# A change to a kernel

A Trainium2 kernel in raw Bass. Each change is traced through the code before it is run; then its result is given, and at the end why.

## The inputs

From the reference program:

~~~python
D_MODEL = 1024
BATCH = 1
SEQ = 512
DEPTH = 2
CHUNK = 64
HEAD_DIM = 64
ROPE_THETA = 10000.0
EPS = 1e-6
NEG_INF = -1e30
A_Q_HEADS = 8
A_KV_HEADS = 2
A_WINDOW = 128
A_WIN_CHUNKS = A_WINDOW // CHUNK
B_HEADS = 8
B_PREV_CHUNKS = 8
B_MAX_REL = 128
C_HEADS = 8
C_V_DIM = 2 * HEAD_DIM
Q_BLOCK = 128
A_Q = A_Q_HEADS * HEAD_DIM
A_KV = A_KV_HEADS * HEAD_DIM
A_W = A_Q
B_W = B_HEADS * HEAD_DIM
EVEN_IN = A_Q + 2 * A_KV + A_W + 4 * B_W
EVEN_MIX = A_W + B_W
C_QK = C_HEADS * 2 * HEAD_DIM
C_W = C_HEADS * C_V_DIM
ODD_IN = 2 * C_QK + 2 * C_W
N_EVEN = (DEPTH + 1) // 2
N_ODD = DEPTH // 2
EVEN_SIZES = (A_Q, A_KV, A_KV, A_W, B_W, B_W, B_W, B_W)
N_A_LAYERS = DEPTH // 2
N_B_LAYERS = DEPTH - N_A_LAYERS
DN_ALPHA = (2 * DEPTH) ** 0.25
DN_BETA = (8 * DEPTH) ** -0.25
SSD_EXPAND = 2
SSD_D_INNER = SSD_EXPAND * D_MODEL
SSD_HEAD_DIM = 64
SSD_N_HEADS = SSD_D_INNER // SSD_HEAD_DIM
SSD_N_GROUPS = 8
SSD_HEADS_PER_GROUP = SSD_N_HEADS // SSD_N_GROUPS
SSD_D_STATE = 128
def setup_inputs(seed=0):
    out = dict(first_inputs(seed))
    for name, value in second_inputs(seed + 1).items():
        if name != "x":
            out[name + "_2"] = value
    return out
def setup_inputs(seed=0):
    import zlib
    import numpy as np
    out = dict(_drawn_inputs(seed))
    spreads = {}
    factors = {'ev_norm': 8.0,
     'ev_a_q_norm': 8.0,
     'ev_a_k_norm': 8.0,
     'ev_a_sinks': 8.0,
     'ev_b_q_norm': 8.0,
     'ev_b_k_norm': 8.0,
     'od_norm': 3.398,
     'od_q_norm': 6.374,
     'od_k_norm': 6.62,
     'od_lambda_k1': 3.255,
     'od_lambda_k2': 5.13,
     'od_subln': 7.354,
     'ssd_conv_b_2': 50.256,
     'ssd_D_2': 27.32,
     'ssd_norm_g_2': 25.755,
     'kv_norm_g_2': 8.0,
     'kv_up_k_2': 2.795,
     'q_norm_g_2': 8.0,
     'ffn_conv_b_2': 6.657}
    for name, (base, spread) in spreads.items():
        noise = np.random.default_rng([zlib.crc32(name.encode()), seed]).standard_normal(out[name].shape)
        drawn = base * np.exp(spread * noise) if base else spread * noise
        out[name] = __import__('jax').numpy.asarray(drawn.astype(out[name].dtype))
    for name, factor in factors.items():
        out[name] = (out[name] * factor).astype(out[name].dtype)
    return out
~~~

## The kernel

This version passes the check below. Parts that the changes do not touch are left out, as marked.

~~~python
import math
from contextlib import ExitStack
from dataclasses import dataclass, field
import concourse.bass as bass
from concourse import mybir
import numpy as np
F32 = mybir.dt.float32
F32R = mybir.dt.float32r
I32 = mybir.dt.int32
ACT = mybir.ActivationFunctionType
ALU = mybir.AluOpType
AX = mybir.AxisListType
# ... lines 13 to 16 left out
NSTAGE = 3
NWR = 3
C_ID, C_ONE, C_BLK, C_PERM, C_TRI, C_CAUS = 0, 128, 256, 384, 512, 640
C_INV, C_E6, C_E5, C_SGN, C_E5S, C_L20 = range(768, 774)
C_SEL, C_COS, C_SIN = 774, 808, 1320
# ... lines 22 to 35 left out
for _n, _c in B_SIZES:
    B_OFF[_n] = _o
    _o += _c
B_N = _o
def cols(ap, k, n=128):
    return ap[:, k * n:(k + 1) * n]
# ... lines 42 to 68 stand in the diff
           "y_d": 746, "gnrm": 746, "mask": 112, "bias_s": 285, "bias_m": 112, "neg_sink": 101, "neg_g": 101,
           "sink_mn": 159, "sink_x": 159, "sums": 168, "rec": 177, "rec2": 152, "mix_c": 160, "sub_e": 160,
           "sub_a": 160, "lam_m": 216, "lam_r": 220, "lam_d": 160, "lam_o": 154, "sub_g": 142, "xs": 418, "seg": 343,
           "st0": 189, "st": 285, "dt_b": 292, "dt_o": 292, "dta": 292, "cum_n": 291, "wend_a": 291, "wend_m": 294,
           "rot": 430, "zero": 485, "w_lo": 2396, "cen": 749, "ln_cen": 749, "ln_mul": 749, "res_al": 749, "res_add": 749}
PE_DEEP, DMA_DEEP, HOP, OVERLAP = 165, 2200, 36, 90
# ... lines 75 to 77 left out
        self.ap, self.freed, self.idle = ap, [], True
class Use:
    def __init__(self, slot):
        self.slot, self.ap, self.freed, self.ready = slot, slot.ap, slot.freed, []
        slot.freed, slot.idle = [], False
    def release(self, *ends):
        self.slot.freed, self.slot.idle = list(ends), True
# ... lines 85 to 87 left out
    def release(self, *ends):
        self.ends += ends
        self.left -= 1
        if not self.left:
            self.use.release(*self.ends)
# ... lines 93 to 97 left out
def ring(aps, freed=()):
    out = Ring([Slot(a) for a in aps])
    for s in out.slots:
        s.freed = list(freed)
    return out
@dataclass
class Weight:
# ... lines 105 to 107 left out
    loaded: tuple = None
# ... lines 109 to 119 left out
    def over(self, k, step, i=None):
# ... lines 121 to 129 left out
    step: object = None
    ready: float = 0.0
class Plan:
    def __init__(self, mem, T, weights):
        self.mem, self.T = mem, T
        self.steps = {n: [] for n in STEPS}
# ... lines 136 to 142 stand in the diff
        self.slots = slots = [Slot(a) for a in mem["psum"]]
        self.pj, self.aux, self.sb = Ring(slots[0:2]), Ring([slots[2], slots[5]]), Ring(slots[3:5])
        self.at, self.ob = Ring(slots[3:6]), Ring(slots[6:8])
        self.pj3, self.ob3 = Ring(slots[0:3]), Ring(slots[5:8])
        self.tmp, self.long = ring(mem["tmp"]), ring(mem["long"])
        c = mem["const"]
# ... lines 149 to 155 left out
    def when(self, o):
# ... lines 157 to 164 left out
        if isinstance(o, Weight):
            return self.when([o.loaded, o.hi, o.lo])
        return 0.0
    def ready(self, kind, o):
        if kind in ("mm", "mm_half", "mm_tok"):
            x, kk = (o[4], o[5]) if kind == "mm_tok" else (o[3], o[4])
            done = x.half[o[5]] if kind == "mm_half" else x.t
            return max(self.when([done[kk]]), self.when(o[1]), self.when(o[0].bank.freed))
        return self.when(list(o)) + HOP
    def length(self, kind, o):
        n = o[-1] if o and isinstance(o[-1], int) else 0
        if kind == "score":
            return sum(max(n / 2.4, 100) + 14 for _ in o[1])
        if kind == "flip":
            return 109 * n
        if kind == "pv":
# ... lines 181 to 183 left out
        if kind in ("exp", "flip_a", "head_hi", "u_in"):
            return (353 if kind == "exp" else 205) + 0.82 * n
        if kind in ("mn", "flip_d", "add_b", "mix_d", "head_lo", "down_lo"):
            return 160 + 1.04 * n
        whole = LENGTHS.get(kind, LENGTH[ENGINE[kind]])
        return whole if n != 256 else whole / 2 if kind == "ones" else 170 + (whole - 170) / 2
    def put(self, kind, *o):
        name = ENGINE[kind]
        self.steps[name].append((kind, o))
        self.place[kind].append(len(self.steps[name]))
        step = (kind, len(self.place[kind]))
        t = max(self.idle[name], self.ready(kind, o)) + self.length(kind, o)
        self.idle[name] = t - (OVERLAP if name in ("act", "dve") else 0)
        self.ends[step] = t + (PE_DEEP if name == "pe" else DMA_DEEP if kind in DMA else 0)
        return step
# ... lines 199 to 202 left out
    def start(self, rank, gen, last=False):
        task = Task(rank, gen, last)
        at = next((i for i, t in enumerate(self.tasks) if t.rank > rank), len(self.tasks))
        self.tasks.insert(at, task)
        try:
            self.forward(task)
        except StopIteration:
            self.tasks.remove(task)
    def run(self, *gens):
        for rank, gen in gens:
            self.start(rank, gen)
        while any(not (t.last and gens) for t in self.tasks):
# ... lines 215 to 230 left out
            if split is not None and (best is None or split < at):
                self.split_weight(self.nsplit)
# ... lines 233 to 236 left out
            try:
                self.forward(best, self.put(*best.step))
            except StopIteration:
                self.tasks.remove(best)
    def take(self, ring):
        return Use(min((s for s in ring.slots if s.idle), key=lambda s: self.when(s.freed)))
    def taken(self, ring):
        while not ring.free():
            yield ring.free
        return self.take(ring)
    def fence(self):
        return [(k, sum(1 for q, _ in self.steps[n] if q == k)) for n in ("pe", "act", "dve", "pool")
                for k in [q for q, _ in self.steps[n] if q != "table"][-1:]]
    def load(self, m):
        src = self.weights[m]
        n = src.shape[1] if len(src.shape) == 2 else src.shape[1] * src.shape[2]
        w = Weight(m, src, n)
        self.w.append(w)
        over = [self.w[m - NSTAGE].hi, self.w[m - NSTAGE].lo] if m >= NSTAGE else self.xload[0] if m else []
        w.loaded = self.put(f"w_in{m % NSTAGE}", w, over)
    def next_split(self):
        m = self.nsplit
        if m >= len(self.weights) or (m >= NWR and not self.w[m - NWR].over):
            return None
        used = self.when(self.w[m - NWR].used) if m >= NWR else 0.0
        loaded = self.when(self.w[m].loaded) if m < len(self.w) else 0.0
        return max(used, loaded, self.idle["act"])
    def split_weight(self, m):
        for d in range(self.nload, min(m + NSTAGE, len(self.weights))):
            self.load(d)
            self.nload = d + 1
        w = self.w[m]
        over = [self.w[m - NWR].used] if m >= NWR else []
        w.hi = self.put("w_hi", w, over)
        w.lo = self.put("w_lo", w)
        self.nsplit = m + 1
        for d in range(self.nload, min(m + 1 + NSTAGE, len(self.weights))):
            self.load(d)
            self.nload = d + 1
# ... lines 276 to 280 left out
    def weight(self, src):
        n = self.ask(src)
        while self.nsplit <= n:
            yield lambda: self.nsplit > n
        return self.w[n]
    def proj_g(self, x, srcs):
        u = Unit((yield from self.taken(self.pj)))
        k0, total = 0, sum(s.shape[1] for s in srcs)
        for src in srcs:
            w = yield from self.weight(src)
            for k in range(src.shape[1]):
# ... lines 292 to 294 left out
                u.done = w.used = yield ("mm", u, w, k, x, kk, kk == 0, kk == total - 1)
# ... lines 296 to 298 left out
    def proj_wide_g(self, x, srcs, banks=None):
# ... lines 300 to 302 left out
        for part in range(len(parts)):
            for i, s in enumerate(srcs):
# ... lines 305 to 307 left out
                for k in range(k0, k0 + s[part].shape[1]):
                    while x.t[k] is None:
                        yield lambda: x.t[k] is not None
                    us[i].done = w.used = yield ("mm", us[i], w, k - k0, x, k, k == 0, False)
# ... lines 312 to 316 left out
        while len(at) < len(srcs) or min(at) < total:
# ... lines 318 to 326 left out
            us[i].done = ws[i].used = yield ("mm", us[i], ws[i], at[i] - k0, x, at[i], at[i] == 0, at[i] == total - 1)
# ... lines 328 to 330 left out
    def proj_border_g(self, x, srcs, done):
        banks = Ring(self.pj.slots + ([] if len(self.pj.slots) > 2 else [self.slots[7]]))
        ns, us, at, total = [self.ask(s) for s in srcs], [], [], srcs[0].shape[1]
        def more():
            return len(us) < len(ns) and self.nsplit > ns[len(us)] and banks.free()
# ... lines 336 to 338 left out
        while len(us) < len(ns) or any(a != [total, total] for a in at):
# ... lines 340 to 348 left out
            us[j].done = w.used = yield ("mm_half", us[j], w, k, x, k, i, k == 0, k == total - 1)
# ... lines 350 to 353 left out
    def proj_halves_g(self, x, srcs, done):
        ws = []
        for i in range(2):
            for j, parts in enumerate(srcs):
                u = Unit((yield from self.taken(self.pj)))
                kk, total = 0, sum(s.shape[1] for s in parts)
                for n, s in enumerate(parts):
# ... lines 361 to 363 left out
                    for k in range(s.shape[1]):
                        u.done = w.used = yield ("mm_half", u, w, k, x, kk, i, kk == 0, kk == total - 1)
# ... lines 366 to 368 left out
    def proj_tok_g(self, x, srcs, us):
        k0, total = 0, sum(s.shape[1] for s in srcs)
        for src in srcs:
            w = yield from self.weight(src)
            n = src.shape[2]
            for k in range(src.shape[1]):
# ... lines 375 to 377 left out
                for b in range(4):
                    us[b].done = w.used = yield ("mm_tok", us[b], w, k, n, x, kk, b, kk == 0, kk == total - 1)
            w.over = True
            k0 += src.shape[1]
    def split_g(self, src, hi, lo, ready, freed, n=512):
        a = yield ("split_hi", src, hi, ready, freed, n)
        return (yield ("split_lo", src, hi, lo, a, n))
# ... lines 385 to 387 left out
    def rms_g(self, bank, summed, srcs, toks, gain, x, freed, i=None):
# ... lines 389 to 396 left out
        for k in range(len(srcs) + 2):
            if k < len(srcs):
                v = yield from self.taken(self.tmp)
                v.ready = [(yield ("nrm", v.ap[:, cs], v.freed, srcs[k], gain(k), root, t, toks[k], n))]
# ... lines 401 to 408 left out
    def halves_g(self, src, ready, dst, parts, freed=()):
# ... lines 410 to 414 left out
        dst.ready = ends
# ... lines 416 to 431 left out
        dst.ready = his + twice + ends
# ... lines 433 to 436 left out
    def qk_prep_g(self, u, gain, rope, key, pool, done):
        s = yield from self.taken(self.tmp)
        a = yield ("qsq", s, u)
        st = yield from self.taken(self.aux)
        r = yield from self.taken(self.tmp)
        t = yield ("blk", st, s, a)
# ... lines 443 to 446 left out
        b = yield ("qk_n", g, u, gain, r, tr)
        u.bank.release(b)
        r.release(b)
        g.ready = [b]
        if rope:
            g = yield from self.rope_g(g)
        dst = yield from self.taken(pool)
        g.release(*(yield from (self.split_q_g if key == "q" else self.split_k_g)(g.ap, g.ready, dst)))
        done(dst)
# ... lines 456 to 469 stand in the diff
    def flip_g(self, blocks, n, ready, pts):
        pt = yield from self.taken(pts)
        tb = yield from self.taken(self.aux)
        t = yield ("flip", tb, blocks, ready, n)
        on = "flip_a" if self.idle["act"] < self.idle["dve"] else "flip_d"
        pt.ready = [(yield (on, pt, tb, t, 128 * n))]
        tb.release(pt.ready[0])
        return pt, t
class LayerNorm:
    def __init__(self, P, gain, bias, x=None):
        self.P, self.res, self.gain, self.bias, self.x = P, P.mem["res"], gain, bias, x
        self.kept = [[] for _ in range(8)]
        self.tok, self.c, self.after, self.squares, self.acc, self.freed = {}, {}, {}, [], None, None
    def center(self, k):
        P, x = self.P, self.res[:, k, :]
# ... lines 485 to 487 left out
        s.ready = [(yield ("csq", s.ap, s.freed, x, self.c[k], 512))]
        self.after[k] = list(s.ready)
# ... lines 490 to 508 left out
    def add(self, k, tok):
        P, res = self.P, self.res
# ... lines 511 to 518 left out
        if k == 3:
            self.pivot = yield from P.taken(Ring(P.slots[3:4]))
            self.p_used = []
            t = yield ("ones", self.pivot.ap, self.pivot.freed, self.first.ap, self.first.ready, True, True, 512)
# ... lines 523 to 530 left out
        P = self.P
# ... lines 532 to 540 left out
    def half(self, i, toks):
        P, res, cs = self.P, self.res, HALF[i]
        part = lambda b: b.ap[:, cs]
        acc, shift, pivot, d = part(self.acc), part(self.shift), part(self.pivot), part(self.d)
        acc_t, shift_t, c, after = list(self.acc_t), list(self.shift_t), dict(self.c), {}
# ... lines 546 to 561 left out
        tm = yield ("ones", part(mean), mean.freed, shift, shift_t, True, True, 256)
        self.shift.release(tm)
        ts = yield ("ones", part(sq), sq.freed, acc, acc_t, True, True, 256)
# ... lines 565 to 591 left out
    def store(self, i, j):
        if j % 2:
            self.P.put("out", i, j - 1, [kept[-1] for kept in self.kept[j - 1:j + 1]])
class SquareNorm:
    def __init__(self, P, gain, x):
        self.P, self.res, self.gain, self.x, self.acc, self.freed = P, P.mem["res"], gain, x, None, None
        self.toks = [None] * 8
    def add(self, k, tok):
        P = self.P
        self.toks[k] = tok
        s = yield from P.taken(P.tmp)
        s.ready = [(yield ("sq", s.ap, s.freed, self.res[:, k, :], tok, 512))]
# ... lines 604 to 613 left out
    def half(self, i, toks):
        P, cs = self.P, HALF[i]
# ... lines 616 to 626 left out
        t = yield ("ones", part(bank), bank.freed, acc, acc_t, True, True, 256)
# ... lines 628 to 631 left out
        self.P, self.res, self.x, self.freed = P, P.mem["res"], x, freed
# ... lines 633 to 645 left out
def outputs(P, y, srcs, evac, norm, third=lambda: [], wide=3, halves=1, begin=None):
# ... lines 647 to 669 left out
        norm.freed = P.fence()
# ... lines 671 to 676 left out
    yield from P.proj_halves_g(y, [srcs(j) for j in range(k0, 8)], lambda i, j, u: P.start(2, post_half(i, j, u)))
# ... lines 678 to 685 left out
class Gates:
    def __init__(self, P, sg, over):
        self.P, self.sg, self.over = P, sg, over
        self.raw, self.t, self.early = {}, [None] * 8, 0
        self.beside = {5: [4], 6: [5], 7: [6, 7]}
    def first(self, j, u):
        if not self.early:
            self.P.put("table", "silu_and_others", [])
# ... lines 694 to 696 left out
        if None not in self.t[0:4]:
            self.P.put("table", "natural_log_exp_and_others", [])
    def bring(self, j, u):
        self.raw[j] = yield ("gate_in", self.sg[:, j, :], u, self.over)
        u.bank.release(self.raw[j])
        if j % 2:
            P = self.P
            P.put("table", "silu_and_others", [])
            for i in (j - 1, j):
                self.t[i] = P.put("gate_s", self.sg[:, i, :], self.raw[i])
            P.put("table", "natural_log_exp_and_others", [])
class Halves:
    def __init__(self, P, n):
        self.P, self.n, self.small = P, n, n <= 256
    def banks(self):
        P, n = self.P, self.n
# ... lines 713 to 730 left out
    def freed(self, uses):
        return [u.freed for u in uses]
def even_layer(P, norm):
# ... lines 734 to 737 left out
    for _, _, l0, l1 in mem["kz"]:
        P.zeroed = [P.put("zero", z) for z in (l0[64:128, :], l1[0:64, :])]
    P.put("table", "natural_log_exp_and_others", [])
    x = Acts(H, L, 8)
    gates = Gates(P, mem["e_sg"], [])
    def first_norm(i):
# ... lines 744 to 755 left out
        bank = yield from P.taken(P.aux)
        t = yield ("ones", bank.ap[:, cs], bank.freed, acc.ap[:, cs], [t, P.pload], True, True, 256)
# ... lines 758 to 763 left out
    qs, ks = ring(mem["qz"]), ring(mem["kz"])
    rl, pr, pts = ring(mem["small"]), ring(mem["pr"]), ring(mem["e_pt"])
    got = {}
    negsink = lambda fb: mem["bro"][:, B_OFF["sink"] + fb:B_OFF["sink"] + fb + 5:4]
    def bias():
        for n in ("a_qn", "b_qn"):
            tgain.append((yield ("neg_g", P.V(n), P.pload)))
        for h in range(8):
            t = yield ("bias_s", bt[:, h, :], P.B("t256", h), P.bload)
            tb.append((yield ("bias_m", bt[0:64, h, 192:256], t)))
            if h == 0:
                tneg.append((yield ("neg_sink", P.B("sink", 0, 8), P.later)))
# ... lines 776 to 781 left out
    def va_post(u):
# ... lines 783 to 785 left out
        bank = yield from P.taken(P.aux)
        t = yield ("va_t", bank, vf, t)
        vf.release(t)
        tv.append((yield ("va_out", va, bank, t)))
        bank.release(tv[-1])
    def vb_post(b, u):
        t = yield ("v_in", vb[:, b, :], u, [])
        u.bank.release(t)
        tv.append(t)
    def stream():
        yield from P.proj_border_g(x, [w[j] for j in range(3)], lambda j, u: P.start(4, gates.first(j, u)))
# ... lines 797 to 807 left out
        for fb in range(1, 8):
# ... lines 809 to 813 left out
            for j in gates.beside.get(fb, ()):
                u = yield from P.proj_g(x, [w[j]])
                P.start(5, gates.bring(j, u))
        rt.extend((yield from outputs(P, y, lambda j: [T["e_out"][j]], evac, norm, third, halves=2)))
    def finish(fb, ob, mn, sm, ends):
# ... lines 819 to 830 left out
        f = yield ("feat", ob, o, t)
# ... lines 832 to 839 left out
    def back(fb, i, kb0, halves, tiles, ob, mn, sm, ends):
        nb = halves.n // 128
        for hs in ([(0, 1)] if halves.small else [(0,), (1,)]):
# ... lines 843 to 848 left out
            for at, hh in enumerate(hs):
                vs = [va[:, kb0 + b, hh * 64:hh * 64 + 64] if fb < 4 else
                      vb[:, kb0 + b, (2 * fb - 8 + hh) * 64:(2 * fb - 7 + hh) * 64] for b in range(nb)]
                t = yield ("pv", ob, (2 * i + hh) * 64, 64, [pt.ready, tv],
# ... lines 853 to 857 left out
    def attend():
        while len(tv) < 5 or len(tb) < 8:
            yield lambda: len(tv) == 5 and len(tb) == 8
        for fb in range(8):
# ... lines 862 to 868 left out
            for i in range(4):
# ... lines 870 to 874 left out
                for hh in range(2):
                    t.append((yield ("score", g.s[:, hh, :], [(q.ap[hh], k.ap[hh]), (q.ap[hh], k.ap[2 + hh])], i, kb0,
# ... lines 877 to 912 left out
def odd_layer(P, x, rt, parts, freed, over):
# ... lines 914 to 922 left out
    for j in range(2):
        lq, lk = (mem["lqk"][:, 128 * j + o:128 * j + o + 64] for o in (0, 64))
        t = P.put("lam_m", lq, lk, P.lload)
        t = P.put("lam_r", lam[:, j:j + 1], lq, t)
        tl.append(P.put("lam_e", lam[:, j:j + 1], t))
    t = P.put("lam_d", lam, tl)
    tlam = P.put("lam_o", lam, t)
    tsub = P.put("sub_g", P.V("subln"), P.pload)
    tgain = P.put("neg_g", P.V("od_qn"), P.pload)
    qs, ks, rl, rs, pr, pts = (ring(mem[n], over) for n in ("qz", "kz", "small", "r8", "o_pr", "o_pt"))
# ... lines 933 to 940 left out
    def v_post(b, half, u):
        t = yield ("v_in", v[:, b, half * 512:(half + 1) * 512], u, over)
        u.bank.release(t)
        tv.append(t)
    def stream():
        yield from P.proj_border_g(x, [w[j] for j in range(3)], lambda j, u: P.start(4, gates.first(j, u)))
# ... lines 947 to 956 left out
        for h in range(1, 8):
            yield from prep(h, 8 + h, "od_qn", "q", qs)
            u = yield from prep(h, 16 + h, "od_kn", "k", ks)
            for j in gates.beside.get(h, ()):
                u = yield from P.proj_g(x, [w[j]])
                P.start(5, gates.bring(j, u))
        freed.append(u.done)
        yield from outputs(P, y, lambda j: [T["o_out"][j]], evac, parts, third)
    def finish(h, ob, mn, sm, rr, to):
# ... lines 966 to 980 left out
        f = yield ("feat", ob, o, [t2, ends])
# ... lines 982 to 989 left out
    def back(h, i, g, ready, ob, mn, sm, rr, to):
# ... lines 991 to 993 left out
        t = yield ("pv", ob, i * 128, 128, [pt.ready, tv], [cols(pt.ap, b) for b in range(nb)],
# ... lines 995 to 999 left out
    def attend():
        while len(tv) < 8:
            yield lambda: len(tv) == 8
        for h in range(8):
# ... lines 1004 to 1009 left out
            for i in range(4):
# ... lines 1011 to 1014 left out
                for a in range(2):
                    t.append((yield ("score", g.s[:, a, :], [(q.ap[a], k.ap[a]), (q.ap[a], k.ap[2 + a])], i, 0,
# ... lines 1017 to 1051 left out
def ssd(P, x, norm, over):
# ... lines 1053 to 1055 left out
    pj2, P.pj = P.pj, P.pj3
    tmps = P.tmp
    spare = tmps.slots[2:]
    P.tmp = Ring(tmps.slots[0:2])
# ... lines 1060 to 1062 left out
    def steps(u):
# ... lines 1064 to 1067 left out
        t = yield ("dt_t", bank, s1, t)
# ... lines 1069 to 1079 left out
    def decay():
        cb = yield from P.taken(P.at)
        t = yield ("cumsum", cb, dta, dec["dta"])
# ... lines 1083 to 1094 left out
    xr, zr = ring(mem["s_xbc"], old), ring(mem["s_z"], old)
    one = {n: ring([mem[n]], old) for n in ("s_bt", "s_xdt", "s_xw", "s_st", "s_u")}
    one["s_cbm"] = ring([blocks(spare[0].ap, 128)], old)
    seg, ec = ring([s.ap for s in spare[1:4]], old), ring([s.ap for s in spare[4:7]], old)
# ... lines 1099 to 1110 left out
    def zsilu(G):
        G.gate_t += [P.put("zsilu", G.z.ap[:, j, :], G.z_t[j]) for j in range(2)]
    def last_gates():
        while 7 not in got or None in got[7].z_t:
            yield lambda: 7 in got and None not in got[7].z_t
        P.put("table", "silu_and_others", [])
        zsilu(got[7])
        P.put("table", "natural_log_exp_and_others", [])
    def scan(g):
# ... lines 1120 to 1124 left out
        P.put("table", "silu_and_others", [])
        x_t = [P.put("xsilu", X[:, j, :], G.x_t[j]) for j in (2, 3, 0, 1)]
        if g:
            zsilu(got[g - 1])
        P.put("table", "natural_log_exp_and_others", [])
# ... lines 1130 to 1134 left out
        t = yield ("bc_t", tb, X, x_t)
# ... lines 1136 to 1220 left out
    def group_norm(g, y2):
# ... lines 1222 to 1229 left out
        t = yield ("ones", bank.ap, bank.freed, ss[0].ap, [t], True, True, 512)
# ... lines 1231 to 1280 left out
    P.pj = pj2
def ffn(P, layer, x, kept, norm, over):
# ... lines 1283 to 1286 left out
    pj2, P.pj = P.pj, Ring([P.slots[i] for i in (0, 1, 7, 3)])
    at, halves, gated = y.t, {}, []
    wc = lambda tap, c: P.V("fw", (layer * 3 + tap) * 44 + c)
    def post(c, u):
# ... lines 1291 to 1296 left out
        if c == j:
            if not gated:
                P.put("table", "silu_and_others", [])
            t = yield ("fsilu", a, t)
            gated.append(t)
            if len(gated) == 22:
                P.put("table", "natural_log_exp_and_others", [])
        a.ready = [t]
# ... lines 1305 to 1322 left out
        yield from outputs(P, y, down, evac, norm, wide=1)
    evac = lambda j, u, cs: ("res_al", res[:, j, cs], u, cs, [kept[j], x.t[j]])
    P.run((8, stream()))
    P.pj = pj2
def rotation(P):
    ti, tp, tf = (yield from P.taken(P.tmp)), (yield from P.taken(P.tmp)), (yield from P.taken(P.tmp))
    pi32, ang, kf = ti.ap.bitcast(I32), tp.ap, tf.ap
    ld = P.put("pos_in", pi32, ti.freed)
# ... lines 1331 to 1336 left out
    for off, quarter in ((C_SIN, 0.0), (C_COS, 0.25)):
        dst = P.c(off, 512)
        t = yield ("rot", "turns", kf, ang, quarter, [tang, tf.freed, P.rope_used] + tabs)
# ... lines 1340 to 1350 left out
    t1 = yield ("sine", P.c(C_SIN, 512), tabs)
    t2 = yield ("sine", P.c(C_COS, 512), tabs)
    t1 = yield ("rot", "times", P.c(C_SIN, 512), P.c(C_SIN, 512), P.c(C_SGN, 1), [t1])
    P.rope_ready = [t1, t2]
def mla(P, x, kept, norm, over):
# ... lines 1356 to 1363 left out
        dst.ready = [(yield ("lat", dst, u, over))]
        u.bank.release(*dst.ready)
    def latent(us, gain, c, freed):
        bank = yield from P.taken(P.aux)
        for k, u in enumerate(us):
# ... lines 1369 to 1372 left out
            t = yield ("ones", bank.ap, bank.freed, s.ap, q, k == 0, k == len(us) - 1, 512)
            s.release(t)
        yield from P.rms_g(bank, t, [u.ap for u in us], [u.ready for u in us], lambda k: P.V(gain, k), c, freed)
    v = mem["m_v"]
    tv = []
    def v_post(b, half, u):
        t = yield ("v_in" if b % 2 else "v_a", v[:, b, half * 512:(half + 1) * 512], u, over)
# ... lines 1380 to 1388 left out
    kr.freed = [over]
# ... lines 1390 to 1392 left out
    def k_turn():
        while not g.ready:
            yield lambda: g.ready
        turned = yield from P.rope_g(g)
        turned.release(*(yield from P.split_one_g(turned.ap, turned.ready, kr)))
# ... lines 1398 to 1408 left out
        q.ready = [t]
        u.bank.release(t)
        got["q"][h] = q
    def r_post(h, u):
        c = yield from P.taken(P.tmp)
        c.ready = [(yield ("q_in", c, u, -scale))]
        u.bank.release(c.ready[0])
        turned = yield from P.rope_g(c)
        r = yield from P.taken(rings["m_qr"])
        r0, r1 = r.ap
        turned.release(*(yield from P.halves_g(turned.ap, turned.ready, r, [(up, r0[up, :], r0[down, :]),
                                                                           (down, r1[down, :], r1[up, :])])))
        got["r"][h // 2] = r
    def stream():
# ... lines 1423 to 1430 left out
        for n in ("m_qn", "m_kn", "m_qr", "small", "m_p", "m_pt"):
            rings[n] = ring(mem[n], [over, u.done])
# ... lines 1433 to 1449 left out
    def finish(h, ob, mn, sm, to):
# ... lines 1451 to 1455 left out
        f = yield ("feat", ob, o, t)
# ... lines 1457 to 1459 left out
    def back(h, i, p, n, e, ob, mn, sm, to):
# ... lines 1461 to 1463 left out
        t = yield ("pv", ob, i * 128, 128, [pt.ready, tv], [cols(pt.ap, b) for b in range(nb)],
# ... lines 1465 to 1469 left out
    def attend():
        for h in range(8):
# ... lines 1472 to 1479 left out
            for i in range(4):
# ... lines 1481 to 1483 left out
                t = yield ("score", S, [(qh, kh), (ql, kh), (qh, kl), (qrot, krh), (qrot, krl)], i, 0, s.freed,
# ... lines 1485 to 1505 left out
def order(mem, T, weights):
    P = Plan(mem, T, weights)
    P.pload = [P.put("const_in"), P.put("vec_in")]
    P.xload = ([], [])
    for i in range(2):
        for k in range(2):
            t = P.put(f"x_in{2 * i + k}", i, k)
            P.xload[i].extend([t] * 4)
        if i == 0:
            for m in range(min(NSTAGE, len(weights))):
                P.load(m)
                P.nload = m + 1
    P.later = [P.put("bro_in"), P.put("table_in")]
    P.rope_ready = P.later
    P.lload = [P.put("lqk_in")]
    P.bload = [P.put("bias_in"), P.later]
# ... lines 1522 to 1525 left out
    x2, freed = acts(), []
# ... lines 1527 to 1540 left out
class Lane:
    def __init__(self, e, P, S):
        self.e, self.P, self.S, self.seen = e, P, S, {}
    def wait_ge(self, step):
        if isinstance(step, list):
            for s in step:
                self.wait_ge(s)
        elif step is not None:
# ... lines 1549 to 1555 stand in the diff
def pe_program(e, P, S):
    pe = Lane(e, P, S)
    ident, ones = P.c(C_ID), P.c(C_ONE)
    for kind, o in P.steps["pe"]:
        if kind == "mm":
            u, w, k, x, kk, first, last = o
# ... lines 1562 to 1569 left out
            e.matmul(u.bank.ap, lo, x.h[:, kk, :], start=False, stop=last).then_inc(S["mm"], 1)
        elif kind == "mm_half":
# ... lines 1572 to 1581 left out
            e.matmul(out, lo, x.h[:, kk, part], start=False, stop=last,
                     skip_group_check=True).then_inc(S["mm_half"], 1)
        elif kind == "mm_tok":
# ... lines 1585 to 1594 left out
            e.matmul(out, x.l[:, kk, toks], hi, start=False, stop=last).then_inc(S["mm_tok"], 1)
        elif kind == "ones":
            out, freed, x, ready, first, last, n = o
            if first:
                pe.wait_ge(freed)
            pe.wait_ge(ready)
            e.matmul(out, ones, x, start=first, stop=last, skip_group_check=True).then_inc(S["ones"], 1)
        elif kind == "blk":
            st, s, squared = o
# ... lines 1604 to 1614 stand in the diff
            pe.wait_ge(ready)
            for j, (q, k) in enumerate(passes):
                t = e.matmul(out, q[:, i * 128:i * 128 + 128], k[:, kb0 * 128:kb0 * 128 + n], start=(j == 0),
                             stop=(j == len(passes) - 1))
            t.then_inc(S["score"], 1)
        elif kind == "flip":
# ... lines 1621 to 1625 left out
            t.then_inc(S["flip"], 1)
        elif kind == "pv":
# ... lines 1628 to 1633 left out
            t.then_inc(S["pv"], 1)
        elif kind == "feat":
# ... lines 1636 to 1639 left out
            t.then_inc(S["feat"], 1)
        elif kind == "va_t":
# ... lines 1642 to 1646 left out
            t.then_inc(S["va_t"], 1)
        elif kind == "dt_t":
# ... lines 1649 to 1654 left out
            t.then_inc(S["dt_t"], 1)
        elif kind == "cumsum":
# ... lines 1657 to 1661 left out
            e.matmul(cb.ap[:, 128:256], ones, flat, start=True, stop=True).then_inc(S["cumsum"], 1)
        elif kind == "bc_t":
# ... lines 1664 to 1668 left out
            t.then_inc(S["bc_t"], 1)
# ... lines 1670 to 1722 left out
def act_program(e, P, S):
# ... lines 1724 to 1726 left out
    for kind, o in P.steps["act"]:
        if kind == "table":
# ... lines 1729 to 1731 left out
        elif kind == "w_hi":
            w, over = o
            act.wait_ge(w.loaded)
            act.wait_ge(over)
            e.activation(P.mem["wh"][w.m % NWR][:, 0:w.n], P.mem["stage"][w.m % NSTAGE][:, 0:w.n],
# ... lines 1737 to 1868 left out
        elif kind == "a_exp":
            alog, loaded = o
            act.wait_ge(loaded)
# ... lines 1872 to 1943 left out
def dve_program(e, P, S):
    dve = Lane(e, P, S)
    for kind, o in P.steps["dve"]:
        if kind == "nrm":
# ... lines 1948 to 1951 left out
            e.scalar_tensor_tensor(x, src, gain, r, ALU.mult, ALU.mult).then_inc(S["nrm"], 1)
        elif kind == "split_lo":
            src, hi, lo, rounded, n = o
            dve.wait_ge(rounded)
            e.tensor_tensor(lo, src, hi.bitcast(F32), ALU.subtract).then_inc(S["split_lo"], 1)
        elif kind == "v_in":
# ... lines 1958 to 1960 left out
            e.tensor_copy(dst, u.bank.ap).then_inc(S["v_in"], 1)
        elif kind == "va_out":
            va, bank, ready = o
            dve.wait_ge(ready)
            e.tensor_copy(va, blocks(bank.ap, 128)).then_inc(S["va_out"], 1)
        elif kind == "bias_s":
            bt, far, loaded = o
            dve.wait_ge(loaded)
            e.tensor_scalar(bt, bt, far, -1.0, ALU.subtract, ALU.mult).then_inc(S["bias_s"], 1)
        elif kind == "bias_m":
            bt, scaled = o
            dve.wait_ge(scaled)
            e.memset(bt, FAR).then_inc(S["bias_m"], 1)
        elif kind == "neg_sink":
            sink, loaded = o
            dve.wait_ge(loaded)
            e.tensor_scalar(sink, sink, -1.0, None, ALU.mult).then_inc(S["neg_sink"], 1)
        elif kind == "neg_g":
            gain, loaded = o
            dve.wait_ge(loaded)
            e.tensor_scalar(gain, gain, -0.125, None, ALU.mult).then_inc(S["neg_g"], 1)
        elif kind == "qk_n":
            dst, u, (gain, gain_ready), r, rooted = o
            dve.wait_ge(gain_ready)
            dve.wait_ge(rooted)
# ... lines 1986 to 1997 stand in the diff
            dve.wait_ge(cos_part)
            e.tensor_tensor(dst.ap, dst.ap, x.ap, ALU.add).then_inc(S["rope_add"], 1)
        elif kind == "mask":
            s, scored = o
            dve.wait_ge(scored)
# ... lines 2003 to 2037 left out
        elif kind == "o_n":
# ... lines 2039 to 2041 left out
            e.tensor_tensor(blocks(out.ap, n), blocks(ob.ap, n),
                            r.unsqueeze(2).to_broadcast([128, 512 // n, n]), ALU.mult).then_inc(S["o_n"], 1)
        elif kind == "y_g":
            y, ob, gain, gate, turned, ready = o
            dve.wait_ge(turned)
            dve.wait_ge(ready)
            dve.freed(y)
            if gain is None:
                e.tensor_tensor(y.ap, ob.ap, gate, ALU.mult).then_inc(S["y_g"], 1)
            else:
                e.scalar_tensor_tensor(y.ap, ob.ap, gain, gate, ALU.mult, ALU.mult).then_inc(S["y_g"], 1)
# ... lines 2053 to 2062 left out
        elif kind == "lam_m":
            lq, lk, loaded = o
            dve.wait_ge(loaded)
            e.tensor_tensor(lq, lq, lk, ALU.mult).then_inc(S["lam_m"], 1)
# ... lines 2067 to 2078 left out
        elif kind == "sub_g":
            gain, loaded = o
            dve.wait_ge(loaded)
            e.tensor_scalar(gain, gain, 1.0 - LAMBDA_INIT, None, ALU.mult).then_inc(S["sub_g"], 1)
        elif kind == "sub_e":
            out, total, eps, ready = o
            dve.wait_ge(ready)
            e.scalar_tensor_tensor(out, total, eps, total, ALU.mult, ALU.mult).then_inc(S["sub_e"], 1)
# ... lines 2087 to 2094 left out
        elif kind == "mix_c":
            c, total, lam, inverted = o
            dve.wait_ge(inverted)
            e.scalar_tensor_tensor(c, total, c, lam[:, 3:4], ALU.mult, ALU.mult).then_inc(S["mix_c"], 1)
        elif kind == "mix_d":
            p, p2, c, ready, n = o
            dve.wait_ge(ready)
            e.scalar_tensor_tensor(p, p2, c, p, ALU.mult, ALU.add).then_inc(S["mix_d"], 1)
        elif kind == "tap":
            v, u, weight, sh, ready = o
            dve.wait_ge(ready)
            e.scalar_tensor_tensor(v[:, sh:], u.bank.ap[:, 0:SEQ - sh], weight, v[:, sh:], ALU.mult,
                                   ALU.add).then_inc(S["tap"], 1)
        elif kind == "xs":
            dst, at, tb, hh, scale, turned, scale_ready = o
            dve.wait_ge(turned)
# ... lines 2111 to 2113 left out
            e.tensor_tensor(dst.ap[:, :, at * 64:(at + 1) * 64], src[:, :, hh, :],
                            scale.unsqueeze(2).to_broadcast([128, 4, 64]), ALU.mult).then_inc(S["xs"], 1)
        elif kind == "cbm":
# ... lines 2117 to 2119 left out
            e.tensor_tensor(cbm.ap, blocks(bank.ap, 128), P.c(C_TRI).unsqueeze(1).to_broadcast([128, 4, 128]),
                            ALU.mult).then_inc(S["cbm"], 1)
# ... lines 2122 to 2127 left out
        elif kind == "seg_m":
# ... lines 2129 to 2131 left out
            e.tensor_tensor(sg.ap, sg.ap, cbm.ap.rearrange("p a b -> p (a b)"), ALU.mult).then_inc(S["seg_m"], 1)
# ... lines 2133 to 2137 left out
        elif kind == "st":
# ... lines 2139 to 2142 left out
            e.scalar_tensor_tensor(st.ap[:, at(c)], st.ap[:, at(c - 1)], cc.ap[:, c * 128 + 127:c * 128 + 128],
                                   us.ap[:, at(c)], ALU.mult, ALU.add).then_inc(S["st"], 1)
        elif kind == "cc_m":
# ... lines 2146 to 2149 left out
            e.tensor_tensor(cc.ap, cc.ap, X[:, 3, :], ALU.mult).then_inc(S["cc_m"], 1)
        elif kind == "y_d":
# ... lines 2152 to 2155 left out
            e.scalar_tensor_tensor(yg.ap, x, skip, yb.ap, ALU.mult, ALU.add).then_inc(S["y_d"], 1)
        elif kind == "y_z":
# ... lines 2158 to 2160 left out
            e.tensor_tensor(yg.ap, yg.ap, z, ALU.mult).then_inc(S["y_z"], 1)
# ... lines 2162 to 2166 left out
        elif kind == "gnrm":
# ... lines 2168 to 2170 left out
            e.scalar_tensor_tensor(yg, yg, gain, r, ALU.mult, ALU.mult).then_inc(S["gnrm"], 1)
# ... lines 2172 to 2185 left out
        elif kind == "dta":
# ... lines 2187 to 2189 left out
            e.scalar_tensor_tensor(dta, dt, -1.0, P.B("alog", 0, 32).unsqueeze(1).to_broadcast([128, 4, 32]),
                                   ALU.mult, ALU.mult).then_inc(S["dta"], 1)
        elif kind == "cum_n":
            cum, cb, summed = o
            dve.wait_ge(summed)
            e.tensor_scalar(cum.rearrange("p a b -> p (a b)"), cb.ap[:, 0:128], -1.0, None,
                            ALU.mult).then_inc(S["cum_n"], 1)
# ... lines 2197 to 2205 left out
        elif kind == "wend_m":
# ... lines 2207 to 2209 left out
            e.tensor_tensor(flat(wend), flat(wend), flat(dt), ALU.mult).then_inc(S["wend_m"], 1)
# ... lines 2211 to 2214 left out
        elif kind == "res_al":
# ... lines 2216 to 2218 left out
            e.scalar_tensor_tensor(res, res, ALPHA, u.bank.ap[:, part], ALU.mult, ALU.add).then_inc(S["res_al"], 1)
        elif kind == "var":
# ... lines 2221 to 2223 left out
            e.scalar_tensor_tensor(d, sq, 1.0 / 1024, d, ALU.mult, ALU.subtract).then_inc(S["var"], 1)
        elif kind == "ln_cen":
# ... lines 2226 to 2229 left out
            e.scalar_tensor_tensor(x, mean, -1.0 / 1024, x, ALU.mult, ALU.add).then_inc(S["ln_cen"], 1)
        elif kind == "ln_mul":
# ... lines 2232 to 2234 left out
            e.tensor_tensor(x, x, r, ALU.mult).then_inc(S["ln_mul"], 1)
# ... lines 2236 to 2239 left out
        elif kind == "cen":
# ... lines 2241 to 2244 left out
            e.scalar_tensor_tensor(x, pivot, -1.0 / 512, x, ALU.mult, ALU.add).then_inc(S["cen"], 1)
# ... lines 2246 to 2257 left out
        elif kind == "ftap":
            a, u, weight, sh, ready = o
            dve.wait_ge(ready)
            e.scalar_tensor_tensor(a.ap[:, sh:], u.bank.ap[:, 0:SEQ - sh], weight, a.ap[:, sh:], ALU.mult,
                                   ALU.add).then_inc(S["ftap"], 1)
        elif kind == "fmul":
# ... lines 2264 to 2266 left out
            e.tensor_tensor(a, a, b, ALU.mult).then_inc(S["fmul"], 1)
# ... lines 2268 to 2274 left out
        elif kind == "down_lo":
            src, hi, lo, rounded, scale, n = o
            dve.wait_ge(rounded)
            e.scalar_tensor_tensor(lo, src, scale, hi.bitcast(F32), ALU.mult, ALU.subtract).then_inc(S["down_lo"], 1)
        elif kind == "rot":
# ... lines 2280 to 2283 left out
            elif what == "times":
                e.tensor_scalar(out, args[0], args[1], None, ALU.mult).then_inc(S["rot"], 1)
            elif what == "turns":
                e.tensor_scalar(out, args[0], 1.0 / (2 * math.pi), args[1], ALU.mult, ALU.add).then_inc(S["rot"], 1)
            elif what == "less":
                e.scalar_tensor_tensor(out, args[0], args[1], args[2], ALU.mult, ALU.add).then_inc(S["rot"], 1)
# ... lines 2290 to 2293 left out
def pool_program(e, P, S):
    pool = Lane(e, P, S)
    for kind, o in P.steps["pool"]:
        if kind == "w_lo":
            w, = o
            pool.wait_ge(w.hi)
            e.tensor_tensor(P.mem["wl"][w.m % NWR][:, 0:w.n], P.mem["stage"][w.m % NSTAGE][:, 0:w.n],
                            P.mem["wh"][w.m % NWR][:, 0:w.n].bitcast(F32), ALU.subtract).then_inc(S["w_lo"], 1)
        elif kind == "rope_c":
            dst, g, ready, table = o
            pool.wait_ge(ready)
# ... lines 2305 to 2310 stand in the diff
    for kind, o in P.steps["sp"]:
        if kind[:4] == "w_in":
            w, over = o
            dst = mem["stage"][w.m % NSTAGE][:, 0:w.n]
            if len(w.src.shape) == 3:
                dst = dst.rearrange("p (a b) -> p a b", a=w.src.shape[1])
            sp.wait_ge(over)
# ... lines 2318 to 2321 left out
            e.dma_start(mem["res"][:, part[0], part[1]], T["x"][:, part[0], part[1]]).then_inc(S[kind], 16)
        elif kind == "bro_in":
            e.dma_start(mem["bro"], T["bro"]).then_inc(S["bro_in"], 16)
        elif kind == "table_in":
            e.dma_start(mem["const"][:, C_COS:C_N], T["const"][:, C_COS:C_N]).then_inc(S["table_in"], 16)
        elif kind == "bias_in":
# ... lines 2328 to 2333 stand in the diff
            e.dma_start(dst, T["pos"]).then_inc(S["pos_in"], 16)
        elif kind == "out":
            i, k, kept = o
            sp.wait_ge(kept)
            e.dma_start(P.out[:, k:k + 2, HALF[i]], mem["res"][:, k:k + 2, HALF[i]]).then_inc(S["out"], 16)
    sp.wait_ge(("out", 8))
def build(nc, T, out):
    with ExitStack() as ctx:
        sem = lambda n: ctx.enter_context(nc.semaphore(n))
        S = {kind: sem("s_" + kind) for kind in ENGINE if kind != "table"}
# ... lines 2344 to 2364 left out
        mem["stage"] = [at(f"st{i}", o + i * 4 * K, [128, 1024]) for i in range(NSTAGE)]
        o += NSTAGE * 4 * K
        mem["const"] = at("const", o, [128, C_N])
        mem["s_ct"] = at("s_ct", o + 4 * C_SIN, [128, 512], F32R)
# ... lines 2369 to 2429 left out
        P = order(mem, T, order(mem, T, []).seen)
        P.out = out
# ... lines 2432 to 2447 left out
def constants():
# ... lines 2449 to 2453 left out
    c[:, C_PERM:C_PERM + 128] = (p[:, None] == (p ^ 32)[None, :])
# ... lines 2455 to 2460 left out
    c[:, C_SIN:C_SIN + 512] = np.sin(ang) * sign[:, None]
# ... lines 2462 to 2540 left out
~~~

## The check

Each version is built for the chip and then run in the instruction-level simulator with its race detector on. The run must end, and the outputs must be finite and agree with the reference within bounds. A version can fail by a data race, a semaphore race, a deadlock, NaN or inf, wrong values, a read of memory that it has not written, or a refusal by the build. The simulator fills memory that was never written with NaN and refuses most reads of bytes that still belong to an earlier tile.

## Change 1, to the kernel above

~~~diff
--- before.py
+++ after.py
@@ -42,27 +42,27 @@
 def blocks(ap, n):
     return ap.rearrange("p (a b) -> p a b", b=n)
 STEPS = {
-    "pe": ("mm", "mm_half", "mm_tok", "ones", "blk", "perm", "score", "flip", "pv", "feat", "va_t", "dt_t", "cumsum",
+    "pe": ("mm", "mm_half", "mm_tok", "ones", "blk", "score", "flip", "pv", "feat", "va_t", "dt_t", "cumsum",
            "bc_t", "x_t", "cb", "u_mm", "cum_t", "cum_b", "y_mm"),
     "act": ("w_hi", "table", "sq", "ln", "rs", "split_hi", "gate", "va_in", "qsq", "exp", "sink", "flip_a",
             "sub_sq", "lam_e", "conv0", "z_in", "xsilu", "zsilu", "bt", "u_in", "cc_e", "sg_e", "dt_in", "dt_abs",
             "dt_e", "dt_ln", "a_exp", "ct_hi", "sel", "wend_e", "gsq", "gln", "grs", "msq", "ln_out", "ln_hi", "csq",
             "f0", "fsilu", "sine", "lat", "q_in", "v_a", "head_hi", "gate_in", "gate_s"),
-    "dve": ("nrm", "split_lo", "v_in", "va_out", "bias_s", "bias_m", "neg_sink", "neg_g", "qk_n", "rope_s", "rope_add",
+    "dve": ("nrm", "split_lo", "v_in", "va_out", "bias_s", "bias_m", "neg_sink", "neg_g", "qk_n", "rope_add",
             "mask", "add_b", "mn", "sink_mn", "flip_d", "sink_x", "sums", "rec", "o_n", "y_g", "res_add", "acc",
             "lam_m", "lam_r", "lam_d", "lam_o", "sub_g", "sub_e", "sub_a", "rec2", "mix_c", "mix_d", "tap", "xs",
             "cbm", "seg", "seg_m", "st0", "st", "cc_m", "y_d", "y_z", "gadd", "gnrm", "dt_b", "dt_o", "dta", "cum_n", "ct_lo",
             "wend_a", "wend_m", "x8", "res_al", "var", "ln_cen", "ln_mul", "ln_lo", "cen", "shift", "first", "ftap",
             "fmul", "rot", "zero", "head_lo", "down_lo"),
-    "pool": ("w_lo", "rope_c"),
+    "pool": ("w_lo", "rope_c", "rope_s"),
     "sp": ("w_in0", "w_in1", "w_in2", "x_in0", "x_in1", "x_in2", "x_in3", "bro_in", "table_in", "bias_in", "lqk_in",
-           "pos_in", "out"),
+           "pos_in", "out", "turn0", "turn1"),
     "actq": ("const_in", "vec_in"),
 }
 ENGINE = {kind: name for name, kinds in STEPS.items() for kind in kinds}
 DMA = set(STEPS["sp"]) | set(STEPS["actq"])
 LENGTH = {"pe": 440, "act": 620, "dve": 692, "pool": 1280, "sp": 1300, "actq": 1300}
-LENGTHS = {"mm": 681, "mm_half": 362, "mm_tok": 681, "ones": 857, "blk": 857, "perm": 857, "cumsum": 960, "bc_t": 330, "dt_t": 270,
+LENGTHS = {"mm": 681, "mm_half": 362, "mm_tok": 681, "ones": 857, "blk": 857, "turn0": 2000, "turn1": 2000, "cumsum": 960, "bc_t": 330, "dt_t": 270,
            "cb": 896, "cum_b": 240, "cum_t": 900, "sel": 210, "y_mm": 1750, "w_hi": 1048, "table": 1283, "conv0": 778, "f0": 778, "ln": 680,
            "exp": 0, "lam_e": 204, "sub_sq": 570, "sink": 283, "ln_out": 803, "dt_abs": 309, "dt_e": 309,
            "dt_ln": 309, "a_exp": 213, "wend_e": 311, "bt": 480, "nrm": 747, "qk_n": 750, "tap": 749, "ftap": 749,
@@ -136,7 +136,8 @@
         self.place = {k: [] for k in ENGINE}
         self.weights, self.seen = weights, []
         self.w = []
-        self.nsplit = self.nload = 0
+        self.nsplit = self.nload = self.nturn = 0
+        self.turned = [[], []]
         self.idle = {n: 0.0 for n in STEPS} | {"sp": 1200.0, "actq": 700.0}
         self.ends = {}
         self.tasks = []
@@ -456,14 +457,14 @@
     def rope_g(self, g):
         x = yield from self.taken(self.tmp)
         dst = yield from self.taken(self.tmp)
-        rp = yield from self.taken(self.aux)
-        t = yield ("perm", rp, g, g.ready)
+        k, self.nturn = self.nturn % 2, self.nturn + 1
+        t = yield (("turn0", "turn1")[k], x, g, g.ready, [x.freed, self.turned[k]])
         b2 = yield ("rope_c", dst, g, g.ready, self.rope_ready)
-        b1 = yield ("rope_s", x, rp, t, self.rope_ready)
-        rp.release(b1)
+        b1 = yield ("rope_s", x, t, self.rope_ready)
+        self.turned[k] = [b1]
         b3 = yield ("rope_add", dst, x, b1, b2)
         x.release(b3)
-        g.release(t, b2)
+        g.release(b2, b1)
         dst.ready = [b3]
         self.rope_used = [b1, b2]
         return dst
@@ -1549,7 +1550,7 @@
             kind, n = step
             of, place = (kind, n) if kind in DMA else (ENGINE[kind], self.P.place[kind][n - 1])
             if place > self.seen.get(of, 0):
-                self.e.wait_ge(self.S[kind], 16 * n if kind in DMA else n)
+                self.e.wait_ge(self.S[kind], (64 if kind[:4] == "turn" else 16) * n if kind in DMA else n)
                 self.seen[of] = place
     def freed(self, use):
         self.wait_ge(use.freed)
@@ -1604,11 +1605,6 @@
             pe.freed(st)
             pe.wait_ge(squared)
             e.matmul(st.ap, P.c(C_BLK), s.ap, start=True, stop=True).then_inc(S["blk"], 1)
-        elif kind == "perm":
-            rp, g, ready = o
-            pe.freed(rp)
-            pe.wait_ge(ready)
-            e.matmul(rp.ap, P.c(C_PERM), g.ap, start=True, stop=True).then_inc(S["perm"], 1)
         elif kind == "score":
             out, passes, i, kb0, freed, ready, n = o
             pe.wait_ge(freed)
@@ -1986,12 +1982,6 @@
             dve.wait_ge(u.done)
             dve.freed(dst)
             e.scalar_tensor_tensor(dst.ap, u.bank.ap, gain, r.ap, ALU.mult, ALU.mult).then_inc(S["qk_n"], 1)
-        elif kind == "rope_s":
-            x, rp, permuted, table = o
-            dve.wait_ge(permuted)
-            dve.wait_ge(table)
-            dve.freed(x)
-            e.tensor_tensor(x.ap, rp.ap, P.c(C_SIN, 512), ALU.mult).then_inc(S["rope_s"], 1)
         elif kind == "rope_add":
             dst, x, sin_part, cos_part = o
             dve.wait_ge(sin_part)
@@ -2305,6 +2295,11 @@
             pool.wait_ge(table)
             pool.freed(dst)
             e.tensor_tensor(dst.ap, g.ap, P.c(C_COS, 512), ALU.mult).then_inc(S["rope_c"], 1)
+        elif kind == "rope_s":
+            x, turned, table = o
+            pool.wait_ge(turned)
+            pool.wait_ge(table)
+            e.tensor_tensor(x.ap, x.ap, P.c(C_SIN, 512), ALU.mult).then_inc(S["rope_s"], 1)
 def sp_program(e, P, S):
     sp = Lane(e, P, S)
     mem, T = P.mem, P.T
@@ -2328,6 +2323,12 @@
             e.dma_start(mem["e_bias"], T["bias"]).then_inc(S["bias_in"], 16)
         elif kind == "lqk_in":
             e.dma_start(mem["lqk"], T["lqk"]).then_inc(S["lqk_in"], 16)
+        elif kind[:4] == "turn":
+            x, g, ready, freed = o
+            sp.wait_ge(ready)
+            sp.wait_ge(freed)
+            for r in range(0, 128, 32):
+                e.dma_start(x.ap[r ^ 32:(r ^ 32) + 32, :], g.ap[r:r + 32, :]).then_inc(S[kind], 16)
         elif kind == "pos_in":
             dst, freed = o
             sp.wait_ge(freed)
~~~

### Trace

1. The hunks in order.
 - STEPS: `perm` leaves "pe", `rope_s` moves from "dve" to "pool", and `turn0`, `turn1` join "sp". LENGTHS follows.
 - Plan state: `self.nturn` and `self.turned = [[], []]`.
 - `rope_g`: the `aux` bank goes, a turn step fills `x`, and `rope_s` works in place. The release of `g` becomes `(b2, b1)`.
 - `wait_ge`: factor 64 for turns.
 - PE `perm` and DVE `rope_s` branches are removed, a pool `rope_s` is added, and SP gains a branch of four DMAs.

2. Permutation. The constant was `p[:, None] == (p ^ 32)[None, :]`. The DMA writes `x.ap[r ^ 32:(r ^ 32) + 32, :]` from `g.ap[r:r + 32, :]`. For r = 0, 32, 64, 96 the destinations start at 32, 0, 96, 64. All 128 partitions of `x` are written once, and each row p receives row p ^ 32, as the matmul gave. The sign row lives in `C_SIN` (`np.sin(ang) * sign`), which is unchanged. The values agree.

3. Legality. The source and destination are both tiles in SBUF. The old matmul wrote its result to PSUM; the Trainium skill's DMA page bars a DMA from PSUM, and nothing here is in PSUM now. That matters for the pool too: the old `rope_s` read `rp.ap` in PSUM, which GpSimd may not do, but the new one reads `x.ap` and `P.c(C_SIN, 512)`, both SBUF. The pool's `rope_c` already reads `g.ap` with a constant table. Both sides of each DMA cover 32 partitions of the same columns. Whether every `g` has the dtype of `x` rests on left-out allocation lines; the printed ones take `c` in `r_post` from `self.tmp`.

4. Semaphore arithmetic. One turn issues four DMAs with `.then_inc(S[kind], 16)`, so the first turn0 ends at 64, the second at 128. `place[kind]` counts turns, and the wait is `64 * n`: 64, 128, and so on. Other DMA kinds keep 16. Kinds go from one removed to two added, so the semaphore total grows by one, and `S = {kind: ...}` builds it from ENGINE. A wait for the full 64 is met only when all four DMAs have completed, provided no later turn has begun on that semaphore.

5. Can a later turn of the same parity begin early? The tuple holds `[x.freed, self.turned[k]]`. For turn 1 (k=0) the list is empty. After it, `self.turned[0] = [b1]`, and b1 is a `rope_s` that waited for 64. Turn 3 (k=0) then waits for b1 on SP before its first DMA, so 64 cannot be met by its increments. In that sequence there is order, and turn 2 uses the other semaphore.

6. The list is read when the generator reaches the yield, while `self.turned[k]` is set only after `rope_s` has been put. If a third rope reached its yield before the first one's `rope_s` was put, it would carry the old list, and its DMAs could help fill the first wait. How many ropes are live at once? `qk_prep_g` appears to run beside the stream, since `prep` returns `u` at once. A projection is eight "mm" steps of 681, about 5.4 us on PE, so two projections separate a rope from the next of its parity: about 10.9 us, more when score and pv steps share PE. A turn lasts 2000 plus DMA_DEEP 2200, then `rope_c` at 1280 and `rope_s` at 1280. The `rope_s` is put at about 4.2 to 8 us after the turn, with SP possibly held by a `w_in` behind a `w_lo`. The pool per projection is 2396 + 2560, under 5.4 us.

7. The same for the mla part: `r_post` runs once for two heads (`got["r"][h // 2]`), with other projections between, and each of its ropes needs three `tmp` slots. Three open ropes would take nine slots; `spare = tmps.slots[2:]` with `spare[4:7]` shows at least nine. So the tmp ring does not forbid three; spacing in the plan is what separates them. The choice of `best` stands in left-out lines, so an overlap of three is possible but not shown.

8. Buffer hazards. `x` is written by DMA after SP waits `x.freed`; `rope_s` waits the turn, and the pool's own write follows the data's landing. `rope_add` waits b1 and b2 and releases `x` with b3. `g` is read by the turn and by `rope_c`; releasing at b1 implies the turn's completion, since b1 waited on it. Dropping `t` from the release therefore loses nothing.

9. `rope_add` waits b1 first. b1's place on the pool is above b2's, so `seen["pool"]` skips the wait on b2. Does b1 imply b2? The skill's GPSIMD page warns that cores run ahead, yet each core finishes its share of N before starting N+1, and completion needs all eight. A finished `rope_s` therefore means every core finished `rope_c`. Neither instruction reads what the other writes, so the in-order warning on stale reads does not touch this pair.

10. Tables. `rotation` rewrites `C_SIN` after `P.rope_used = [b1, b2]`, now both on pool; `s_ct` overlays it. `fence` includes pool, so the move of the reader to pool is still covered, and each `rope_s` is also followed by a DVE `rope_add`. `pool.wait_ge(table)` keeps the first read behind `table_in`.

11. Deadlock. SP is now a mixed queue: weight loads wait on `w_hi`, `w_lo`, and turns wait on `qk_n`, `q_in` or `lat`, besides `x.freed` and `self.turned[k]`. Every wait names a step already put, and each queue keeps put order, so the put order itself is a valid schedule. A `w_in` before a turn delays it but waits on nothing later. The removed `aux` bank only frees a resource. No cycle follows.

12. Weighing. The data path, counts, legality and releases close. The riskiest new access is the reuse of `turn0`/`turn1` by a later rope; `[x.freed, self.turned[k]]` with `self.turned[k] = [b1]` orders it unless three ropes are open, which the projection spacing makes unlikely though not excluded. The forecast is a pass, with a semaphore race as the leading alternative.

Verdict before the run: it passes the check (chance of passing: 62 in 100).

### Result

The version failed with a semaphore race.

~~~text
SemaphoreRace: SP (I-18818) increments semaphore 247:s_turn1 from 320 to 336 and is not ordered after Pool (I-17991)'s wait for it >= 320, which can be met by SP (I-18802) (incremented it to 272), SP (I-18803) (incremented it to 288), SP (I-18804) (incremented it to 304), SP (I-18805) (incremented it to 320) and also by SP (I-18803) (incremented it to 288), SP (I-18804) (incremented it to 304), SP (I-18805) (incremented it to 320) and this update: on hardware the wait may pass after either.
~~~

## Trying a fix

Step 6 found it: s_turn1's fifth turn ends at 320, and its sixth turn's first DMA, I-18818, raises it to 336 with a stale `self.turned[k]`, unordered after Pool's wait in I-17991. Each semaphore must be held until its `rope_s` is put.

~~~diff
--- before.py
+++ after.py
@@ -137,6 +137,6 @@
         self.weights, self.seen = weights, []
         self.w = []
-        self.nsplit = self.nload = self.nturn = 0
-        self.turned = [[], []]
+        self.nsplit = self.nload = 0
+        self.turns = Ring([Slot("turn0"), Slot("turn1")])
         self.idle = {n: 0.0 for n in STEPS} | {"sp": 1200.0, "actq": 700.0}
         self.ends = {}
@@ -458,9 +458,9 @@
         x = yield from self.taken(self.tmp)
         dst = yield from self.taken(self.tmp)
-        k, self.nturn = self.nturn % 2, self.nturn + 1
-        t = yield (("turn0", "turn1")[k], x, g, g.ready, [x.freed, self.turned[k]])
+        turn = yield from self.taken(self.turns)
+        t = yield (turn.ap, x, g, g.ready, [x.freed, turn.freed])
         b2 = yield ("rope_c", dst, g, g.ready, self.rope_ready)
         b1 = yield ("rope_s", x, t, self.rope_ready)
-        self.turned[k] = [b1]
+        turn.release(b1)
         b3 = yield ("rope_add", dst, x, b1, b2)
         x.release(b3)
~~~

A semaphore returns to the ring only after its `rope_s` is put, so the next turn on it carries that step and SP waits for it. A third rope now stalls holding three `tmp` slots; the two ahead already own theirs, so planning should proceed. Every wait still names a step put earlier. What remains is a second fault hidden by the first, or a left-out `Ring` detail. Chance of passing: 82 in 100.

The patched version passed the check.

The pass confirms that holding each semaphore until `rope_s` is put closes the race, and no second fault showed; it was not run on a chip. The patch cures the fault, because `turn.freed` carries the previous b1 to SP. It gives up letting a rope put its turn while both semaphores are held. Holding each semaphore until its `rope_s` is put is enough, but it is not the only order that would do: holding it until its turn is put, and having SP wait for that turn's full count before the next turn on it, would also order the increments. That the stalled rope holds three `tmp` slots rests on left-out lines for `g` outside `r_post`.

## Why change 1 failed

An increment that a `>=` wait did not count, and that could help meet it in place of a counted one, must be ordered after the wait or the counted increments. DMA completions do not order themselves, and with a stale `self.turned[k]` SP waited for neither. Before the change, `perm` and `rope_s` counted by 1 in queue order, so later increments followed counted ones. The Trainium skill's DMA page gives the harm: two DMAs in flight sharing a semaphore let waits pass early, with stale data seen on trn2. `rope_s` could read rows of `x` not yet landed.

The trace in hindsight. Step 5 ran the ropes one after another, so `self.turned[0] = [b1]` was always set in time. Step 6 then asked the right question, but answered it with durations: "two projections separate a rope from the next of its parity". Those are planner estimates, not an order; its own sum puts Pool at 2396 + 2560 = 4956 against 5448 for a projection, little slack.

Step 7 found that the tmp ring does not forbid the overlap, yet step 12 forecast a pass on the spacing while granting that the overlap was not excluded. Steps 7 and 12 also asked for too much in requiring three open ropes: two open ropes of one parity suffice, since the rope between them may already have finished. Step 8 took the wait of `rope_s` as proof that the turn had completed, and step 12 counted the releases as closed; as that wait could pass early, b1 assured neither that `x` had landed nor that the turn had finished reading `g`.

`run` puts one step of whichever task it picks, so another rope can reach its own yield before `self.turned[k]` is set. Step 4 had stated a sufficient condition, that no later turn has begun on the semaphore, and no printed line of the failing version enforced it for overlapping ropes. The patched version does so with `self.taken(self.turns)` and the SP wait for `turn.freed`.

To carry over. When concurrent generator tasks alternate over a few DMA semaphores, check that a line keeps a task from capturing its reuse guard before the step that the guard must name has been recorded, be it the previous user's consuming wait or the DMAs which that wait counts; estimated spacing is not an order.
